# A change to a kernel

A Trainium2 kernel in raw Bass. Each change is traced through the code before it is run; then its result is given, and at the end why.

## The inputs

From the reference program:

~~~python
D_MODEL = 1024
BATCH = 1
SEQ = 256
DEPTH = 1
DEC_BATCH = 1
DEC_SEQ = 2048
PAST_LEN = 128
N_ATTN_HEADS = 4
QK_DIM = 64
V_DIM = 2 * QK_DIM
ATTN_WIDTH = N_ATTN_HEADS * V_DIM
QK_WIDTH = N_ATTN_HEADS * 2 * QK_DIM
N_FOURIER_GROUPS = 4
FOURIER_GROUP_DIM = 128
FOURIER_WIDTH = N_FOURIER_GROUPS * FOURIER_GROUP_DIM
MIX_WIDTH = ATTN_WIDTH + FOURIER_WIDTH
IN_WIDTH = 2 * QK_WIDTH + ATTN_WIDTH + FOURIER_WIDTH
D_FF = -(-8 * D_MODEL // (3 * 256)) * 256
ROPE_THETA = 10000.0
Q_BLOCK = 128
LN_EPS = 1e-5
ALPHA = (2 * DEPTH) ** 0.25
BETA = (8 * DEPTH) ** -0.25
N_MOD = 6
kernel_name = 'hymba_fnet_diffattn_deepnorm_encoder'
_drawn_inputs = setup_inputs
def setup_inputs(seed: int = 0) -> dict:
    key = jax.random.key(seed)
    ks = jax.random.split(key, 24)
    nrm = lambda k, shape, s: jax.random.normal(k, shape, jnp.float32) * s
    w_in = nrm(ks[4], (DEPTH, D_MODEL, IN_WIDTH), D_MODEL ** -0.5)
    v_scale = jnp.concatenate([jnp.ones((2 * QK_WIDTH,), jnp.float32),
                               jnp.full((ATTN_WIDTH,), BETA, jnp.float32),
                               jnp.ones((FOURIER_WIDTH,), jnp.float32)])
    w_in = w_in * v_scale
    return {
        'x_prompt': nrm(ks[0], (BATCH, SEQ, D_MODEL), 1.0),
        'x_sample': nrm(ks[1], (DEC_BATCH, DEC_SEQ, D_MODEL), 1.0),
        'c_prompt': nrm(ks[2], (BATCH, D_MODEL), 1.0),
        'c_sample': nrm(ks[3], (DEC_BATCH, D_MODEL), 1.0),
        'w_ada': nrm(ks[5], (DEPTH, D_MODEL, N_MOD * D_MODEL), 0.1 * D_MODEL ** -0.5),
        'b_ada': nrm(ks[6], (DEPTH, N_MOD * D_MODEL), 0.01),
        'w_in': w_in,
        'lambda_q1': nrm(ks[7], (DEPTH, QK_DIM), 0.1),
        'lambda_k1': nrm(ks[8], (DEPTH, QK_DIM), 0.1),
        'lambda_q2': nrm(ks[9], (DEPTH, QK_DIM), 0.1),
        'lambda_k2': nrm(ks[10], (DEPTH, QK_DIM), 0.1),
        'subln_g': 1.0 + nrm(ks[11], (DEPTH, V_DIM), 0.02),
        'w_fourier': nrm(ks[12], (DEPTH, N_FOURIER_GROUPS, FOURIER_GROUP_DIM, FOURIER_GROUP_DIM), FOURIER_GROUP_DIM ** -0.5),
        'w_out': nrm(ks[13], (DEPTH, MIX_WIDTH, D_MODEL), BETA * MIX_WIDTH ** -0.5),
        'ln1_g': 1.0 + nrm(ks[14], (DEPTH, D_MODEL), 0.02),
        'ln1_b': nrm(ks[15], (DEPTH, D_MODEL), 0.02),
        'w_gate': nrm(ks[16], (DEPTH, D_MODEL, D_FF), BETA * D_MODEL ** -0.5),
        'w_up': nrm(ks[17], (DEPTH, D_MODEL, D_FF), BETA * D_MODEL ** -0.5),
        'w_down': nrm(ks[18], (DEPTH, D_FF, D_MODEL), BETA * D_FF ** -0.5),
        'ln2_g': 1.0 + nrm(ks[19], (DEPTH, D_MODEL), 0.02),
        'ln2_b': nrm(ks[20], (DEPTH, D_MODEL), 0.02),
    }
def setup_inputs(seed=0):
    import zlib
    import numpy as np
    out = dict(_drawn_inputs(seed))
    spreads = {}
    factors = {'lambda_q1': 31.712,
     'lambda_k1': 49.64,
     'lambda_q2': 24.467,
     'lambda_k2': 38.392,
     'subln_g': 61.69,
     'ln1_g': 23.651,
     'ln1_b': 23.459,
     'ln2_g': 23.545,
     'ln2_b': 24.214,
     'w_gate': 4.852,
     'w_up': 4.733,
     'w_down': 4.731}
    for name, (base, spread) in spreads.items():
        noise = np.random.default_rng([zlib.crc32(name.encode()), seed]).standard_normal(out[name].shape)
        drawn = base * np.exp(spread * noise) if base else spread * noise
        out[name] = __import__('jax').numpy.asarray(drawn.astype(out[name].dtype))
    for name, factor in factors.items():
        out[name] = (out[name] * factor).astype(out[name].dtype)
    return out
~~~

## The kernel

This version passes the check below. Parts that the changes do not touch are left out, as marked.

~~~python
from contextlib import ExitStack
import math
import concourse.bass as bass
from concourse import mybir
F32 = mybir.dt.float32
F32R = mybir.dt.float32r
ALU = mybir.AluOpType
ACT = mybir.ActivationFunctionType
AX_X = mybir.AxisListType.X
P = 128
D = 1024
KD = D // P
PROMPT, SAMPLE = 256, 2048
PT, ST = PROMPT // P, SAMPLE // P
NT = PT + ST
# ... lines 16 to 21 left out
EPS = 1e-5
# ... lines 23 to 36 left out
    def sem(self, name):
        self.sems.append(self.nc.alloc_semaphore(f"{self.tag}_{name}"))
        return self.sems[-1]
# ... lines 40 to 68 left out
def project(nc, keep, x, cT, w_ada, b_ada, lam_in, mod_rows, w_in, w_hi, rope, qs_d, ks_d, v_d, up_d, fold_d, b0_d, mid_d, q_landed, k_first, stored):
    with ExitStack() as ctx:
# ... lines 71 to 77 left out
        stats, mv = s.sb("stats", [P, 2, 2, 6]), s.sb("mv", [P, 2, 4])
# ... lines 79 to 113 left out
        var_done, rstd_done, xn_done, tp_done = s.sem("var_done"), s.sem("rstd_done"), s.sem("xn_done"), s.sem("tp_done")
# ... lines 115 to 253 left out
        def _(act):
            def split_h(t):
# ... lines 256 to 258 left out
                nc.scalar.activation(h_hi[:, t % 2, :, :], h_raw[:], ACT.Copy).then_inc(hhi_done, 1)
            def split_qk(t):
# ... lines 261 to 263 left out
                nc.scalar.activation(qk_hi[:], qk_tp[:], ACT.Copy).then_inc(qkhi_done, 1)
            def split_w(n):
# ... lines 266 to 268 left out
                nc.scalar.activation(w_hi[:, k, at], place, ACT.Copy).then_inc(w_hi_done, 1)
# ... lines 270 to 274 left out
            nc.scalar.activation(h_hi[:, 0, 0:KD // 2, :], h_raw[:, 0:KD // 2, :], ACT.Copy).then_inc(hhi_half, 1)
            act.wait_ge(h_done, 1)
            nc.scalar.activation(h_hi[:, 0, KD // 2:, :], h_raw[:, KD // 2:, :], ACT.Copy).then_inc(hhi_done, 1)
            for n in range(10, SPLIT_AHEAD):
                split_w(n)
            for t in range(NT):
# ... lines 281 to 289 left out
                nc.scalar.activation(v_out[:], acc[:, 2, :], ACT.Copy).then_inc(v_done, 1)
# ... lines 291 to 295 left out
                nc.scalar.activation(u[:, t % 4, :], acc[:, 3, :], ACT.Copy).then_inc(u_done, 1)
        @block.gpsimd
        def _(pool):
            def rstd(t):
                pool.wait_ge(var_done, t + 1)
                nc.gpsimd.tensor_tensor(mv[:, t % 2, 3:4], mv[:, t % 2, 2:3], keep["minus_half"][:], ALU.pow).then_inc(rstd_done, 1)
# ... lines 302 to 436 left out
        def _(dve):
            half = QK // 2
            def norm(t):
# ... lines 440 to 444 left out
                nc.vector.bn_aggr(mv[:, slot, 0:2], stats[:, slot, :, :])
                dve.drain()
                nc.vector.tensor_scalar(mv[:, slot, 2:3], mv[:, slot, 1:2], EPS, None, ALU.add).then_inc(var_done, 1)
                dve.wait_ge(rstd_done, t + 1)
                nc.vector.tensor_scalar(x_in[:, slot, :], x_in[:, slot, :], mv[:, slot, 0:1], mv[:, slot, 3:4],
# ... lines 450 to 638 left out
def attention(nc, keep, w_hi, q_landed, k_first, left, qs_d, ks_d, v_d, att_d, ahead, up_d, tab_p, w_f, chan):
    with ExitStack() as ctx:
# ... lines 641 to 683 left out
        bound_done, var_done, zs_done = s.sem("bound_done"), s.sem("var_done"), s.sem("zs_done")
# ... lines 685 to 851 left out
        def _(act):
            def take(key):
                act.wait_ge(ring_full, place[key] + 1)
            def store_weights(C, item):
# ... lines 856 to 865 left out
                nc.scalar.activation(dst, src, ACT.Copy).then_inc(ring_read, 1)
            def exponential(N, mp, h):
# ... lines 868 to 873 left out
                if is_prompt(N):
                    act.wait_ge(bound_done, quad_of(N) - 1)
                    for i in range(4):
                        cols = slice(i * PROMPT, (i + 1) * PROMPT)
                        m = nc.scalar.activation(e[:, cols], sc[:, x % 3, cols], ACT.Exp, bias=bias[:, i:i + 1], scale=SC,
                                                 accum_out=total[:, quad_of(N) % 2, mp, i:i + 1])
                else:
                    m = nc.scalar.activation(e[:, h * HALF:(h + 1) * HALF], sc[:, x % 3, :], ACT.Exp, bias=bias[:, 0:1], scale=SC,
                                             accum_out=sums[:, N % 2, h, mp:mp + 1])
                m.then_inc(exp_done, 1)
            for N in range(LAST_STEP):
                C = N - 2
                for g in range(4):
                    for m in quads_with(turned_in, N) if g == 0 else ():
# ... lines 888 to 890 left out
                        nc.scalar.activation(o_sum[:, m % 2, :], o[:], ACT.Copy).then_inc(osum_done, 1)
                    for m in quads_with(turned_in, N) if g == 1 else ():
# ... lines 893 to 895 left out
                        nc.scalar.activation(y[:, m % 2, :, :], ring[:], ACT.Copy, scale=keep["lam_scale"][:, 0:1]).then_inc(ring_read, 1)
                    for m in quads_with(lambda m: turned_in(m) + 2, N) if g == 3 else ():
# ... lines 898 to 900 left out
                        nc.scalar.activation(f_raw[:, m % 2, :], ring[:], ACT.Copy, scale=keep["subln_g"][:, 0:1]).then_inc(ring_read, 1)
# ... lines 902 to 907 left out
        def _(pool):
            pool.wait_ge(ready, 1)
            def bounds(m):
                pool.wait_ge(ratio_done, last_of(m) + 1)
                if m >= 4:
                    pool.wait_ge(var_done, m - 3)
# ... lines 914 to 920 left out
            def squares(m):
                pool.wait_ge(ring_read, place["y", m] + 1)
                if m:
                    pool.wait_ge(var_done, m)
                nc.gpsimd.tensor_tensor(y2[:], y[:, m % 2], y[:, m % 2], ALU.mult).then_inc(y2_done, 1)
            def rescale(m):
                slot = m % 2
                pool.wait_ge(var_done, m + 1)
                nc.gpsimd.tensor_tensor(rstd[:, slot], var[:, slot], halves[:], ALU.pow)
# ... lines 930 to 956 left out
        def _(dve):
            projection_stored(dve)
            nc.vector.memset(halves[:], -0.5)
            nc.vector.memset(coef[:, 0, :], EPS)
# ... lines 961 to 1003 left out
            def variance(m):
# ... lines 1005 to 1019 left out
                nc.vector.tensor_scalar(var[:, slot], var[:, slot], 1e-30, None, ALU.max).then_inc(var_done, 1)
# ... lines 1021 to 1062 left out
def fourier_to_end(nc, keep, ahead, x, fold_d, b0_d, mid_d, up_d, tab_p, tab_s, signs, att_d, w_out, mod_rows, ln1_g, ln1_b, x1_d, h7_d,
                   a_d, dn7_d, out_d, w_gu, w_dn, ln2_g, ln2_b, y):
    with ExitStack() as ctx:
# ... lines 1066 to 1153 left out
        QUEUE = NT // 2
        UNITS = 3 * QUEUE
        STAGE = 7
        W_AT = ((14336, 15360, 16384), (23552, 24576, 25600), (18432, 19456, 26624), (28672, 7168, 8192),
                (29696, 30720, 31744), (33792, 34816, 11264), (12288, 13312, 21504))
        A_AT = (10240, 17408, 27648, 9216, 32768, 20480, 22528)
        W_FREE = ((0, 0, 0, 2), (0, 0, 0, 4), (2, 2, 1, 6), (2, 3, 3, 7), (4, 4, 4, 3), (5, 5, 6, 5), (7, 7, 7, 7))
        A_FREE = (0, 1, 2, 3, 5, 6, 7)
        PIECES = [(c, p, t) for c, ts in ((0, (0, 1, 2, 3)), (1, (0, 1, 2)), (2, (3,)), (2, (0, 1, 2))) for p in range(OPERANDS) for t in ts]
        stage = cut_plain(13824, 512, "i", i=STAGE)
        a_in = [plain[:, at + i * 512:at + (i + 1) * 512] for at in (0, 4096) for i in range(4)] + [ahead[:, i, :] for i in range(4)]
        SLOTS = len(a_in)
        SUM_PLACE = ((1, 1), (0, 1), (1, 0))
        outs = [cut_plain(at, 512, "c d", c=2, d=2) for at in (2048, 10240, 15360)]
        back = [cut_plain(at, D, "c", c=2) for at in (6144, 8192)]
        gate2 = plain[:, 12288:12288 + D]
        norm_g, norm_b = (plain[:, 13312 + i * D:13312 + (i + 1) * D] for i in range(2))
        mv = s.sb("mv", [P, 4, 7])
        stats2 = mv1
        raw_landed, io_landed, alt_landed = s.sem("raw_landed"), s.sem("io_landed"), s.sem("alt_landed")
        wsum_done = s.sem("wsum_done")
        whi_done, wlo_done = s.sem("whi_done"), s.sem("wlo_done")
        h_landed = [s.sem(f"h_landed{i}") for i in range(14)]
        hhi_done, hlo_pool, hlo_dve = s.sem("hhi_done"), s.sem("hlo_pool"), s.sem("hlo_dve")
        prod_done, x_done, silu_done = s.sem("prod_done"), s.sem("x_done"), s.sem("silu_done")
        part_taken = s.sem("part_taken")
        mult_done = s.sem("mult_done")
        a_stored = [s.sem("a_stored0"), s.sem("a_stored1")]
        dnt_landed, t_done, t_stored = s.sem("dnt_landed"), s.sem("t_done"), s.sem("t_stored")
        stage_landed = [s.sem(f"stage_landed{i}") for i in range(STAGE)]
        w2hi_done, w2lo_pool, w2lo_dve = s.sem("w2hi_done"), s.sem("w2lo_pool"), s.sem("w2lo_dve")
        asum_done, s_stored = s.sem("asum_done"), s.sem("s_stored")
        a2_landed = [s.sem(f"a2_landed{i}") for i in range(SLOTS)]
        a2hi_done, a2lo_done = s.sem("a2hi_done"), s.sem("a2lo_done")
        down_done, first_done, taken = s.sem("down_done"), s.sem("first_done"), s.sem("taken")
        back_landed = [s.sem("back_landed0"), s.sem("back_landed1")]
        out_stored = [s.sem(f"out_stored{i}") for i in range(3)]
        row2_landed, gate2_landed = s.sem("row2_landed"), s.sem("gate2_landed")
        joined, var_done, rstd_done, normed = s.sem("final_done"), s.sem("var_done"), s.sem("rstd_done"), s.sem("normed")
        y_done, y_pool = s.sem("y_done"), s.sem("y_pool")
        block = ctx.enter_context(nc.Block())
        def parts(step, first=0):
            for G in range(first, BLOCKS * PARTS):
                step(G // PARTS, G % PARTS, G)
        def place_of(F):
            return "io" if F == 2 else "alt" if F > 2 and F % 2 == 0 else "raw"
        def raw_rows(F, i):
            return {"io": io[:, i, :], "alt": alt[:, i, :], "raw": raw[:, i, :, :].rearrange("p h c -> p (h c)")}[place_of(F)]
        def raw_block(F, i, h):
            return raw_rows(F, i)[:, h * 512:(h + 1) * 512]
        def raw_ready(F):
            sem = {"io": io_landed, "alt": alt_landed, "raw": raw_landed}[place_of(F)]
            return sem, 32 * sum(place_of(f) == place_of(F) for f in range(F + 1))
        def sums_of(F):
            return (both, less) if F else (io[:, 0, :512], io[:, 0, 512:])
        def operand(F, j):
            both, less = sums_of(F)
            return (raw_block(F, 0, 0), less, raw_block(F, 1, 0), raw_block(F, 0, 1), raw_block(F, 1, 1), both, less)[j]
        def opens_next(b, part):
            return b < BLOCKS - 1 and part == PARTS - 2
        def closes(b, part):
            return b < BLOCKS - 1 and part == PARTS - 1
        END = PARTS * BLOCKS - 1
        def h_place(b, j):
            if b == 0:
                return j
            return ((7, 8), (5, 6))[b - 1][j] if j < 2 else h_place(b - 1, j - 2)
        def h_hi(b, j):
            return h_places[h_place(b, j)][0]
        def h_lo(b, j):
            return h_places[h_place(b, j)][1]
        def down_of(b, part):
            if b == 1 and part < PARTS - 3:
                return part
            return part + 6 if b == 2 and 2 <= part < 5 else None
        def chunk_of(b, j, q):
            return CHUNKS7 * b + PAIRS * j + q
        def on_vector(b, j):
            if b == 0:
# ... lines 1233 to 1323 left out
        def _(sp):
# ... lines 1325 to 1460 left out
                    sp.wait_ge(s_stored, 48 * (END + 1))
                k, n = FIRST_PAIR[c], pairs_in(u)
                sp.dma_start(a_in[r % SLOTS][:, 0:n * P], a_d[q, p, :, k:k + n, :].rearrange("p t z -> p (t z)")).then_inc(
                    a2_landed[r % SLOTS], 16)
            def store_out(u):
                c, q = divmod(u, QUEUE)
                sp.wait_ge(joined, 2 * (u + 1))
                sp.dma_start(out_d[c, q], outs[out_place(u)][:].rearrange("p c d z -> p (c d z)")).then_inc(stored_by(u)[0], 16)
            def load_back(u):
                c, q = divmod(u, QUEUE)
                if u < 2:
                    sp.wait_ge(wlo_done, OPERANDS * PHASES)
                    for i in range(2):
                        sp.wait_ge(a_stored[i], 64 * (END // 2 + 1 - i))
                        sp.wait_ge(x1_stored[i], 16 * NT // 2)
                    sp.wait_ge(s_stored, 48 * (END + 1))
                elif u < 2 * QUEUE + 2:
                    sp.wait_ge(joined, 2 * (u - 1))
                else:
                    sp.wait_ge(var_done, 2 * (u - 2 * QUEUE - 1))
                if c:
                    sp.wait_ge(*stored_by(u - QUEUE))
                    sp.dma_start(back[u % 2][:].rearrange("p c z -> p (c z)"), out_d[c - 1, q]).then_inc(back_landed[u % 2], 16)
                else:
                    for i in range(2):
                        sp.dma_start(back[u % 2][:, i, :], x1_d[FFN_ORDER[2 * q + i]]).then_inc(back_landed[u % 2], 16)
            def load_gate2(u):
                if u:
                    sp.wait_ge(joined, 2 * u)
                row = int(u % QUEUE != QUEUE - 1)
                sp.dma_start(gate2, mod_rows[row:row + 1, G2 * D:(G2 + 1) * D].to_broadcast([P, D])).then_inc(gate2_landed, 16)
            def rows_of_the_norm():
                for done in pieces_read():
                    sp.wait_ge(*done)
                sp.dma_start(norm_g, ln2_g.to_broadcast([P, D])).then_inc(row2_landed, 16)
                sp.dma_start(norm_b, ln2_b.to_broadcast([P, D])).then_inc(row2_landed, 16)
# ... lines 1497 to 1503 stand in the diff
            sp.dma_start(mid_raw, mid_d).then_inc(small_landed, 16)
            sp.dma_start(across_raw, signs[0:1, :]).then_inc(small_landed, 16)
            for i in range(2, CHUNKS):
                load_chunk(i)
                if i % 2 and i // 2 - 1 < KD:
                    load_wo(i // 2 - 1)
                if i == 8:
                    load_x(0)
                    load_gate(1)
                    sp.wait_ge(chan_done, 1)
                    sp.dma_start(norm1_b, ln1_b.to_broadcast([P, D])).then_inc(row1_landed, 16)
                if i == 12:
                    sp.wait_ge(chunk_used, PT + 1)
                    load_m(0)
                    load_m(1)
            sp.wait_ge(oplo_done, CHUNKS)
            sp.wait_ge(tablo_done, CHUNKS)
            sp.wait_ge(wo_lo_done, KD)
            load_gate(0)
            sp.dma_start(norm1_g, ln1_g.to_broadcast([P, D])).then_inc(row1_landed, 16)
            for r in range(NT - 1):
                if r == 10:
                    weights(0)
                if r + 2 < NT:
                    load_m(r + 2)
                if r == 16:
                    for c in (9, 10, 11, 12, 13, 4, 5):
                        hidden(0, c // PAIRS, c % PAIRS)
                if r + 1 < NT:
                    load_x(r + 1)
                if r == 15:
                    operands_stored(PT + TILES)
                    for c in range(4):
                        hidden(0, c // PAIRS, c % PAIRS)
                    weights(1)
                    for c in (6, 7, 8):
# ... lines 1540 to 1593 left out
            for u in range(UNITS):
                for r in range(SLOTS + OPERANDS * u, min(SLOTS + OPERANDS * (u + 1), OPERANDS * UNITS)):
# ... lines 1596 to 1600 left out
                if u + 1 < UNITS:
# ... lines 1602 to 1610 left out
            finish(UNITS - 2)
            finish(UNITS - 1)
            for i in range(3):
                sp.wait_ge(*stored_by(UNITS - 1 - i))
        @block.scalar
        def _(act):
            def split_chunk(i):
# ... lines 1618 to 1621 left out
                nc.scalar.activation(tab_hi[:, i % 2, :], tab_raw[i % 3], ACT.Copy).then_inc(tabhi_done, 1)
# ... lines 1623 to 1626 left out
                nc.scalar.activation(op_hi[:, i % 3, :], op_raw[i % 3], ACT.Copy).then_inc(ophi_done, 1)
            def split_wo(k):
                act.wait_ge(wo_landed[k % 2], 16 * (k // 2 + 1))
                nc.scalar.activation(wo_hi[:, k, :], wo_raw[:, k % 2, :], ACT.Copy).then_inc(wo_hi_done, 1)
            def split_sums(part):
# ... lines 1632 to 1634 left out
                for g in range(GROUPS):
                    nc.scalar.activation(sum_hi[:, g, :], bank[:, first_bank(part) + g, :], ACT.Copy).then_inc(shi_done, 1)
            def take_direct(part):
                for g in range(GROUPS):
# ... lines 1639 to 1641 left out
                    nc.scalar.activation(direct[:, g, :], bank[:, first_bank(part) + g, :], ACT.Copy).then_inc(direct_done, 1)
            def split_m(t):
# ... lines 1644 to 1648 left out
                nc.scalar.activation(m_hi[:, t % 2, HEADS:, :], f_of(t), ACT.Copy).then_inc(mhi_done, 1)
            def modulate(t):
# ... lines 1651 to 1655 left out
                for k in range(KD):
                    m = nc.scalar.activation(h2[:, t % 2, k, :], tp[:, k, :], ACT.Identity,
                                             bias=keep["mod"][:, 2 * KD + k, g:g + 1],
                                             scale=keep["mod"][:, 3 * KD + k, g:g + 1])
                m.then_inc(h2_done, 1)
            def moments1(t):
# ... lines 1662 to 1668 left out
                nc.scalar.activation(x1_n, rows, ACT.Copy, accum_out=at[:, 0:1])
                act.drain()
                nc.scalar.activation(at[:, 4:5], at[:, 0:1], ACT.Copy, scale=-1.0 / D)
# ... lines 1672 to 1674 left out
            def normalise1(t):
                act.wait_ge(rstd2_done, t + 1)
                nc.scalar.activation(x1_n[:], x1[:, t % 2, :], ACT.Identity, bias=mv1[:, 1, t % 2, 5:6],
                                     scale=mv1[:, 1, t % 2, 3:4]).then_inc(n2_done, 1)
            def split_w(F, j):
# ... lines 1680 to 1689 left out
                nc.scalar.activation(w_hi[:, j, :], operand(F, j), ACT.Copy).then_inc(whi_done, 1)
            def split_h(b, j):
# ... lines 1692 to 1703 left out
                for q in range(PAIRS):
                    act.wait_ge(*h_ready(b, PAIRS * j + q))
                    src = h_in(b, PAIRS * j + q).rearrange("p (k t) -> p k t", t=P)
                    nc.scalar.activation(h_hi(b, j)[:, :, q * P:(q + 1) * P], src, ACT.Copy).then_inc(hhi_done, 1)
            def copy_first(F, dst):
                act.wait_ge(prod_done, OPERANDS * F + 1)
                nc.scalar.activation(dst, part_bank(F, 0), ACT.Copy).then_inc(x_done, 1)
# ... lines 1711 to 1718 left out
                copy_first(2 * G, sils[G % 2][:, 0, 0, :])
            def silu(G, i, c):
                act.wait_ge(part_taken, (OPERANDS - 1) * 2 * G + 3 + A_ORDER.index((i, c)))
                tile = sils[G % 2][:, i, c, :]
                nc.scalar.activation(tile, tile, ACT.Silu).then_inc(silu_done, 1)
            def split_piece(m):
                c, p, t = PIECES[m]
                act.wait_ge(stage_landed[m % STAGE], 16 * (m // STAGE + 1))
                act.wait_ge(*piece_free(m))
                nc.scalar.activation(w2(p, t)[0], stage[:, m % STAGE, :], ACT.Copy).then_inc(w2hi_done, 1)
            def split_a2(u, p):
                act.wait_ge(*a2_ready(p, u))
                act.wait_ge(*a2_free(p, u))
                nc.scalar.activation(a2(p, u)[0], a2_raw(p, u), ACT.Copy).then_inc(a2hi_done, 1)
            def first_of_unit(u):
                act.wait_ge(down_done, OPERANDS * u + 1)
                if u < 2:
                    act.wait_ge(wlo_done, OPERANDS * PHASES)
                elif u < 2 * QUEUE + 2:
                    act.wait_ge(*stored_by(u - 2))
                elif u == 2 * QUEUE + 2:
                    for done in pieces_read():
                        act.wait_ge(*done)
                else:
                    act.wait_ge(*stored_by(u - 3))
                nc.scalar.activation(outs[out_place(u)][:, 0, 0, :], out_bank(OPERANDS * u), ACT.Copy).then_inc(first_done, 1)
            def moments(u, c):
                n = tile_number(u, c)
                tile, at, unused = out_row(u, c), mv[:, n % 4, :], back[u % 2][:, c, :]
                act.wait_ge(joined, 2 * (2 * QUEUE) + n + 1)
                nc.scalar.activation(unused, tile, ACT.Copy, accum_out=at[:, 0:1])
                act.drain()
                nc.scalar.activation(at[:, 4:5], at[:, 0:1], ACT.Copy, scale=-1.0 / D)
                act.drain()
                nc.scalar.activation(unused, tile, ACT.Square, bias=at[:, 4:5], accum_out=at[:, 1:2]).then_inc(var_done, 1)
            def normalise(u, c):
# ... lines 1755 to 1760 stand in the diff
                if i == 0:
                    act.wait_ge(chan_done, 1)
                    for tr in range(2):
                        nc.scalar.activation(chan_hi[:, tr, :], bank[:, 4 + tr, :], ACT.Copy).then_inc(chi_done, 1)
                if i == 1:
                    act.wait_ge(small_landed, 16 * 3)
                    nc.scalar.activation(across, across_raw, ACT.Copy).then_inc(signs_done, 1)
                    nc.scalar.activation(b0_hi, b0_raw, ACT.Copy).then_inc(b0hi_done, 1)
                    act.wait_ge(mid_summed, 1)
                    nc.scalar.activation(mid_hi[:], bank[:, 6, 0:2 * GROUPS].rearrange("p (g c) -> p g c", c=2), ACT.Copy).then_inc(midhi_done, 1)
                for part in (PROMPT_SET, 0, 1, 2):
                    if i == last_chunk(part) + 2:
                        split_sums(part)
                if i == last_chunk(PROMPT_SET) + 4:
                    for g in range(GROUPS):
                        act.wait_ge(mixed, g + 1)
                        nc.scalar.activation(f_p[:, g, :], bank[:, g, 0:PROMPT], ACT.Copy).then_inc(fp_done, 1)
                for part in (0, 2):
                    if i == last_chunk(part) + 4:
                        take_direct(part)
                if i % 2 and 0 <= i // 2 - 1 < KD:
                    split_wo(i // 2 - 1)
            split_m(0)
            split_m(1)
            split_sums(3)
            for t in range(1, NT - 1):
                if t + 1 < NT:
                    split_m(t + 1)
                for j in {14: (0, 1, 2, 3), 15: (4, 5, 6)}.get(t, ()):
                    split_w(0, j)
                if t == NT - 2:
                    split_h(0, 0)
                elif t >= 2:
                    modulate(t - 2)
                moments1(t - 1)
                if t == NT - 2:
# ... lines 1797 to 1842 left out
            for u in range(UNITS):
                c = pass_of(u)
                for j in range(OPERANDS):
                    if j == 0:
                        first_of_unit(u)
                    if u + 1 < UNITS:
# ... lines 1849 to 1859 left out
            for c in (1, 0):
                normalise(UNITS - 1, c)
        @block.gpsimd
        def _(pool):
# ... lines 1864 to 1875 left out
            def rstd1(t):
                pool.wait_ge(var1_done, t + 1)
                nc.gpsimd.tensor_tensor(mv1[:, 0, t % 2, 3:4], mv1[:, 0, t % 2, 2:3], keep["minus_half"][:],
                                        ALU.pow).then_inc(rstd1_done, 1)
            def rstd2(t):
                pool.wait_ge(var2_done, t + 1)
                nc.gpsimd.tensor_scalar(mv1[:, 1, t % 2, 2:3], mv1[:, 1, t % 2, 1:2], 1.0 / D, EPS, ALU.mult, ALU.add)
                pool.drain()
                nc.gpsimd.tensor_tensor(mv1[:, 1, t % 2, 3:4], mv1[:, 1, t % 2, 2:3], keep["minus_half"][:], ALU.pow)
# ... lines 1885 to 1892 left out
                if t >= 2:
                    pool.wait_ge(x1_stored[slot], 16 * (t // 2))
                    pool.wait_ge(n2_done, t - 1)
                nc.gpsimd.tensor_tensor(x1[:, slot, :], res[slot], norm1_g, ALU.mult)
                pool.drain()
                nc.gpsimd.tensor_tensor(x1[:, slot, :], x1[:, slot, :], norm1_b, ALU.add).then_inc(x1_done, 1)
            def split_w(F, j):
                pool.wait_ge(whi_done, OPERANDS * F + j + 1)
                nc.gpsimd.tensor_tensor(w_lo[:, j, :], operand(F, j), w_hi[:, j, :].bitcast(F32), ALU.subtract).then_inc(wlo_done, 1)
            def split_h(b, j):
                for q in range(PAIRS):
                    if q in on_vector(b, j):
                        continue
                    r = chunk_of(b, j, q)
                    pool.wait_ge(hhi_done, r + 1)
                    src = h_in(b, PAIRS * j + q).rearrange("p (k t) -> p k t", t=P)
                    cols = slice(q * P, (q + 1) * P)
                    nc.gpsimd.tensor_tensor(h_lo(b, j)[:, :, cols], src, h_hi(b, j)[:, :, cols].bitcast(F32), ALU.subtract).then_inc(hlo_pool, 1)
            def split_piece(m):
                c, p, t = PIECES[m]
                pool.wait_ge(w2hi_done, m + 1)
                hi, lo = w2(p, t)
                nc.gpsimd.tensor_tensor(lo, stage[:, m % STAGE, :], hi.bitcast(F32), ALU.subtract).then_inc(w2lo_pool, 1)
            def split_a2(u, p):
                pool.wait_ge(a2hi_done, OPERANDS * u + p + 1)
                hi, lo = a2(p, u)
                nc.gpsimd.tensor_tensor(lo, a2_raw(p, u), hi.bitcast(F32), ALU.subtract).then_inc(a2lo_done, 1)
            def rstd(u, c):
                n = tile_number(u, c)
                at = mv[:, n % 4, :]
                pool.wait_ge(var_done, n + 1)
                nc.gpsimd.tensor_scalar(at[:, 2:3], at[:, 1:2], 1.0 / D, EPS, ALU.mult, ALU.add)
                pool.drain()
                nc.gpsimd.tensor_tensor(at[:, 3:4], at[:, 2:3], at[:, 6:7], ALU.pow)
                pool.drain()
                nc.gpsimd.tensor_tensor(at[:, 5:6], at[:, 4:5], at[:, 3:4], ALU.mult).then_inc(rstd_done, 1)
            def last_rstd(u, c):
# ... lines 1930 to 1940 stand in the diff
                tile = out_row(u, c)
                nc.gpsimd.tensor_tensor(tile, tile, norm_g, ALU.mult)
                pool.drain()
                nc.gpsimd.tensor_tensor(tile, tile, norm_b, ALU.add).then_inc(y_pool, 1)
            nc.gpsimd.memset(mv[:, :, 6], -0.5)
            for i in range(CHUNKS):
                split_table(i)
                if i % 2 and 0 <= i // 2 - 1 < KD:
                    split_wo(i // 2 - 1)
            split_m(0)
            split_m(1)
            for t in range(NT - 1):
                if 2 <= t + 1 < NT:
                    split_m(t + 1)
                for j in {14: (0, 1, 2, 3), 15: (4, 5, 6)}.get(t, ()):
                    split_w(0, j)
                if t == NT - 2:
                    split_h(0, 0)
                rstd1(t)
                if t:
                    rstd2(t - 1)
                if t < NT - 2:
                    scale_and_shift(t)
            for j in (1, 2, 3, 4):
                split_h(0, j)
            rstd1(NT - 1)
            split_h(0, 5)
            split_h(0, 6)
            def step(b, part, G):
                F = 2 * G
                for j in range(OPERANDS):
                    split_w(F + 1, j)
                    if G == 0 and j == 5:
                        rstd2(NT - 2)
                for j in range(OPERANDS):
                    if G < END:
                        split_w(F + 2, j)
                    else:
                        for m in pieces_of(0, j, (0, 1, 2, 3)):
                            if not piece_on_vector(m):
                                split_piece(m)
                        split_a2(0, j)
                    if closes(b, part) and j < OPERANDS - 2:
                        split_h(b + 1, j + 2)
                    if G == 0 and j == 4:
                        rstd2(NT - 1)
                if opens_next(b, part):
                    split_h(b + 1, 0)
                    split_h(b + 1, 1)
            parts(step)
            for u in range(UNITS):
                c = pass_of(u)
                for j in range(OPERANDS):
                    if u + 1 < UNITS:
                        split_a2(u + 1, j)
                    if c < 2 and u % QUEUE == QUEUE - 1:
                        split_piece(piece_at(c + 1, j, 2))
                    if u == QUEUE + 1 + j:
# ... lines 1999 to 2005 stand in the diff
        def _(pe):
            def sums(i):
                part, k = chunk_place(i)
                base = first_bank(part)
                if k == 0:
                    if part == 0:
                        pe.wait_ge(clo_done, 2)
                    if part == 1:
                        pe.wait_ge(fp_done, GROUPS)
                    if part == 2:
                        pe.wait_ge(direct_done, GROUPS)
                    if part == 3:
                        pe.wait_ge(combined, 1)
                pe.wait_ge(tablo_done, i + 1)
                pe.wait_ge(oplo_done, i + 1)
                for g in range(GROUPS):
                    if part == 0 and k == 0 and g >= 2:
                        pe.wait_ge((midlo_done, mid_out)[g - 2], 1)
                    rows = slice(g * P, (g + 1) * P)
                    dst = bank[:, base + g, :]
                    stop = k == (PT - 1 if part == PROMPT_SET else 3)
                    nc.tensor.matmul(dst, op_hi[:, i % 3, rows], tab_hi[:, i % 2, :], start=(k == 0), stop=False)
                    nc.tensor.matmul(dst, op_hi[:, i % 3, rows], tab_lo[:, i % 2, :], start=False, stop=False)
                    if part == 0 and k == 0:
                        if g == 0:
                            pe.wait_ge(signs_done, 1)
                            pe.wait_ge(b0lo_done, 1)
                        nc.tensor.matmul(dst, b0_hi[:, rows], across, start=False, stop=False)
                        nc.tensor.matmul(dst, b0_lo[:, rows], across, start=False, stop=False)
                    m = nc.tensor.matmul(dst, op_lo[:, i % 3, rows], tab_hi[:, i % 2, :], start=False, stop=stop)
                m.then_inc(chunk_used, 1)
            def channels(dst, tr, g, hi, lo, start, stop):
                rows = slice(g * P, (g + 1) * P)
                nc.tensor.matmul(dst, chan_hi[:, tr, rows], hi, start=start, stop=False)
                nc.tensor.matmul(dst, chan_hi[:, tr, rows], lo, start=False, stop=False)
                return nc.tensor.matmul(dst, chan_lo[:, tr, rows], hi, start=False, stop=stop)
# ... lines 2042 to 2162 left out
            for u in range(UNITS):
                unit(u)
        @block.vector
        def _(dve):
# ... lines 2167 to 2203 left out
            def variance1(slot, src):
# ... lines 2205 to 2207 left out
                nc.vector.bn_aggr(mv1[:, 0, slot, 0:2], stats1[:])
                dve.drain()
                nc.vector.tensor_scalar(mv1[:, 0, slot, 2:3], mv1[:, 0, slot, 1:2], EPS, None, ALU.add).then_inc(var1_done, 1)
# ... lines 2211 to 2327 left out
                    dve.wait_ge(first_done, u + 1)
                dve.wait_ge(down_done, OPERANDS * u + p + 1)
                if p == 5:
                    nc.vector.tensor_tensor(c22, c22, src, ALU.add)
                dst, first = ((c12, c11), (c22, c12), (c11, c11), (c21, c22), (c12, c12), (c12, c12))[p - 1]
                nc.vector.tensor_tensor(dst, first, src, ALU.add).then_inc(taken, 1)
                dve.drain()
            def join(u, c):
                if c:
                    dve.wait_ge(*back_ready(u))
                    dve.wait_ge(*gate2_ready(u))
                tile = out_row(u, c)
                nc.vector.tensor_tensor(tile, tile, gate2, ALU.mult)
                dve.drain()
                if pass_of(u):
                    nc.vector.tensor_tensor(tile, tile, back[u % 2][:, c, :], ALU.add).then_inc(joined, 1)
                else:
                    nc.vector.scalar_tensor_tensor(tile, back[u % 2][:, c, :], ALPHA, tile, ALU.mult, ALU.add).then_inc(joined, 1)
            def shift(u, c):
                dve.wait_ge(normed, tile_number(u, c) + 1)
                dve.wait_ge(row2_landed, 32)
                tile = out_row(u, c)
                nc.vector.tensor_tensor(tile, tile, norm_g, ALU.mult)
                dve.drain()
                nc.vector.tensor_tensor(tile, tile, norm_b, ALU.add).then_inc(y_done, 1)
            def join_half(u, c, d):
                if (c, d) == (0, 0):
                    dve.wait_ge(*back_ready(u))
                    dve.wait_ge(*gate2_ready(u))
                half = outs[out_place(u)][:, c, d, :]
                cols = slice(d * 512, (d + 1) * 512)
                nc.vector.tensor_tensor(half, half, gate2[:, cols], ALU.mult)
                dve.drain()
                nc.vector.tensor_tensor(half, half, back[u % 2][:, c, cols], ALU.add).then_inc(joined, 1)
                dve.drain()
                nc.vector.bn_stats(stats2[:, c, d, :], half)
# ... lines 2364 to 2370 stand in the diff
                    for tr in range(2):
                        dve.wait_ge(chi_done, tr + 1)
                        nc.vector.tensor_tensor(chan_lo[:, tr, :], bank[:, 4 + tr, :], chan_hi[:, tr, :].bitcast(F32),
                                                ALU.subtract).then_inc(clo_done, 1)
                if i == 1:
                    dve.wait_ge(b0hi_done, 1)
                    nc.vector.tensor_tensor(b0_lo, b0_raw, b0_hi.bitcast(F32), ALU.subtract).then_inc(b0lo_done, 1)
                    dve.wait_ge(midhi_done, 1)
                    nc.vector.tensor_tensor(mid_lo[:], bank[:, 6, 0:2 * GROUPS].rearrange("p (g c) -> p g c", c=2),
                                            mid_hi[:].bitcast(F32), ALU.subtract).then_inc(midlo_done, 1)
                for part in (PROMPT_SET, 0, 1, 2):
                    if i == last_chunk(part) + 2:
                        split_sums(part)
                if i == 2:
                    dve.wait_ge(mid_mixed, 1)
                    nc.vector.tensor_copy(f_all[:, 0, :, 1, 0], bank[:, 7, 0:2 * GROUPS:2]).then_inc(mid_out, 1)
                if i == last_chunk(1) + 4:
                    combine(0)
            split_sums(3)
            combine(1)
            for t in range(NT - 2):
                if t >= 4 and t % 2 == 0:
                    operands(t - 4)
                residual1(t)
                if t == 14:
                    last_sum_w(0)
                normalise1(t)
                if t == 12:
                    dve.wait_ge(mlo_done, PT + 12)
                    sums_w(0)
            residual1(NT - 2)
            split_h(0, 0)
            dve.wait_ge(mlo_done, NT)
            sums_w(1)
            normalise1(NT - 2)
            operands(NT - 6)
# ... lines 2407 to 2452 left out
                multiply(G, 0)
                if 0 < G < END:
                    last_sum_w(F + 2)
                take_c21(F + 1, up)
                if G == 0:
                    sums_w(2)
                multiply(G, 1)
                if G == 1:
                    operands(NT - 2)
                beside(2)
                take_c22(F + 1, up)
                if G == 0:
                    last_sum_w(2)
                multiply(G, 2)
                beside(3)
                take_c12(F + 1, up)
                multiply(G, 3)
                sums_a(G)
                beside(4)
                if G == 0:
                    operands(NT - 4)
                if G == END:
                    beside(5)
                    beside(6)
                if opens_next(b, part):
                    split_h(b + 1, 0)
                    split_h(b + 1, 1)
            parts(step)
            for u in range(UNITS):
                c = pass_of(u)
                for j in range(OPERANDS):
                    if j:
                        take_product(u, j)
                    if c < 2 and u % QUEUE == QUEUE - 1:
                        for m in pieces_of(c + 1, j, (0, 1)):
                            split_piece(m)
# ... lines 2489 to 2495 stand in the diff
                            join_half(u, 1, 1)
                            variance(u, 1)
                        if j == 6:
                            join_half(u, 0, 1)
                            variance(u, 0)
                    else:
                        if u > 2 * QUEUE + 1 and j == 0:
                            shift(u - 2, 0)
                        if u > 2 * QUEUE and j == 4:
                            shift(u - 1, 1)
                        if j > 4:
                            join(u, 6 - j)
                    if u == UNITS - 1 and j == 0:
                        shift(u - 2, 0)
            for c in (1, 0):
                shift(UNITS - 1, c)
def layer(nc, a):
    def scratch(name, shape, dt=F32):
        return nc.dram_tensor(name, shape, dt, kind="Internal").ap()
    mod_rows = scratch("scr_mod_rows", [2, MOD])
    qs_d, ks_d = (scratch("scr_" + n, [HEADS, 2, MAPS, QK, NT * P]) for n in ("qs_d", "ks_d"))
    v_d = scratch("scr_v_d", [NT, P, 512])
    up_d = scratch("scr_up_d", [PT, P, 512])
    fold_d = scratch("scr_fold_d", [4, 4, P, 512])
    b0_d = scratch("scr_b0_d", [1, 512])
    mid_d = scratch("scr_mid_d", [P, 512])
    att_d = scratch("scr_att_d", [2, HEADS, P, NT * P])
    x1_d = scratch("scr_x1_d", [NT, P, D])
    a_d = scratch("scr_a_d", [NT // 2, OPERANDS, P, FT // 2, P])
    dn7_d = scratch("scr_dn7_d", [FT // 2, 4, P, 512])
    out_d = scratch("scr_out_d", [2, NT // 2, P, 2 * D])
    h7_d = scratch("scr_h7_d", [NT // BLOCK_TILES, OPERANDS, BLOCK_TILES // 2, P, 512])
    with ExitStack() as ctx:
        s = Scope(nc, ctx, "keep")
        keep = {
            "ident": s.sb("ident", [P, P]), "ones": s.sb("ones", [P, P]), "minus_half": s.sb("minus_half", [P, 1]),
# ... lines 2532 to 2556 left out
def constants():
# ... lines 2558 to 2567 left out
    scale = (SAMPLE * P) ** -0.5
    tab_s = np.zeros((4, SAMPLE // 4, SAMPLE // 4), np.float32)
    for par in range(2):
        turn = 2 * np.pi * (np.outer(j, 2 * j + par) % SAMPLE) / SAMPLE
        tab_s[2 * par], tab_s[2 * par + 1] = np.cos(turn) * scale, np.sin(turn) * scale
    tab_s[3, 0] = (1 - 2 * (j % 2)) * scale
    signs = np.stack([1 - 2 * (j % 2), 1 - 2 * (j // 2 % 2)]).astype(np.float32) * np.float32(scale)
# ... lines 2575 to 2611 left out
~~~

## The check

Each version is built for the chip and then run in the instruction-level simulator with its race detector on. The run must end, and the outputs must be finite and agree with the reference within bounds. A version can fail by a data race, a semaphore race, a deadlock, NaN or inf, wrong values, a read of memory that it has not written, or a refusal by the build. The simulator fills memory that was never written with NaN and refuses most reads of bytes that still belong to an earlier tile.

## Change 1, to the kernel above

~~~diff
--- before.py
+++ after.py
@@ -1497,7 +1497,7 @@
             def finish(u):
                 for c in (1, 0):
                     n = tile_number(u, c)
-                    sp.wait_ge(*((y_pool, 1) if n == NT - 3 else (y_done, n + (n < NT - 3))))
+                    sp.wait_ge(*((y_pool, n - NT + 5) if NT - 5 < n < NT - 2 else (y_done, n + 1 if n < NT - 4 else n - 1)))
                     sp.dma_start(y[FFN_ORDER[2 * (u - 2 * QUEUE) + c]], out_row(u, c)).then_inc(stored_by(u)[0], 16)
             load_chunk(1)
             sp.dma_start(b0_raw, b0_d).then_inc(small_landed, 16)
@@ -1755,6 +1755,9 @@
                 n = tile_number(u, c)
                 tile, at = out_row(u, c), mv[:, n % 4, :]
                 act.wait_ge(rstd_done, n + 1)
+                if u == UNITS - 1:
+                    nc.scalar.activation(at[:, 5:6], at[:, 4:5], ACT.Copy, scale=at[:, 3:4])
+                    act.drain()
                 nc.scalar.activation(tile, tile, ACT.Identity, bias=at[:, 5:6], scale=at[:, 3:4]).then_inc(normed, 1)
             for i in range(CHUNKS):
                 split_chunk(i)
@@ -1930,11 +1933,7 @@
                 n = tile_number(u, c)
                 at = mv[:, n % 4, :]
                 pool.wait_ge(var_done, n + 1)
-                nc.gpsimd.tensor_scalar(at[:, 2:3], at[:, 1:2], EPS, None, ALU.add)
-                pool.drain()
-                nc.gpsimd.tensor_tensor(at[:, 3:4], at[:, 2:3], at[:, 6:7], ALU.pow)
-                pool.drain()
-                nc.gpsimd.tensor_scalar(at[:, 5:6], at[:, 0:1], at[:, 3:4], -1.0, ALU.mult, ALU.mult).then_inc(rstd_done, 1)
+                nc.gpsimd.tensor_tensor(at[:, 3:4], at[:, 2:3], at[:, 6:7], ALU.pow).then_inc(rstd_done, 1)
             def scale_and_shift2(u, c):
                 pool.wait_ge(normed, tile_number(u, c) + 1)
                 pool.wait_ge(row2_landed, 32)
@@ -1999,7 +1998,8 @@
                         split_piece(piece_at(2, j, 3))
                     if u > 2 * QUEUE and j in (1, 2):
                         rstd(u - 1, 2 - j)
-            scale_and_shift2(UNITS - 2, 0)
+            for c in (1, 0):
+                scale_and_shift2(UNITS - 2, c)
             for c in (1, 0):
                 last_rstd(UNITS - 1, c)
         @block.tensor
@@ -2364,7 +2364,11 @@
             def variance(u, c):
                 n = tile_number(u, c)
                 dve.drain()
-                nc.vector.bn_aggr(mv[:, n % 4, 0:2], stats2[:, c, :, :]).then_inc(var_done, 1)
+                at = mv[:, n % 4, :]
+                nc.vector.bn_aggr(at[:, 0:2], stats2[:, c, :, :])
+                dve.drain()
+                nc.vector.tensor_scalar(at[:, 2:3], at[:, 1:2], EPS, None, ALU.add)
+                nc.vector.tensor_scalar(at[:, 4:5], at[:, 0:1], -1.0, None, ALU.mult).then_inc(var_done, 1)
             for i in range(CHUNKS):
                 split_op(i)
                 if i == 0:
@@ -2489,7 +2493,6 @@
                     if u == UNITS - 1:
                         if j == 3:
                             join_half(u, 0, 0)
-                            shift(u - 1, 1)
                         if j == 4:
                             join_half(u, 1, 0)
                         if j == 5:
~~~

### Trace

1. The hunks, in order.
 - `finish`: which semaphore and value (`y_pool` or `y_done`) SP awaits before storing tile n.
 - `normalise`: for `u == UNITS - 1`, ACT computes `at[:, 5:6]` from columns 4 and 3, then drains.
 - `last_rstd`: five Pool lines become one `pow`, column 2 to column 3, incrementing `rstd_done`.
 - Pool tail: `scale_and_shift2(UNITS - 2, c)` for c = 1 and 0; it touches `outs` and `y_pool`.
 - `variance`: DVE also writes columns 2 and 4 of `mv`; `var_done` moves to the last write.
 - DVE last unit: `shift(u - 1, 1)` at j = 3 is removed, and its `normed` and `row2_landed` waits go with it.

2. Numbers. NT = 18, QUEUE = 9, UNITS = 27. `tile_number` is left out, but `join(u, 6 - j)` takes c = 1 then c = 0, and `moments` waits `joined` at `2 * (2 * QUEUE) + n + 1`. Hence n = 2(u - 18) + (1 - c). Unit 24 holds tiles 12 and 13, unit 25 holds 14 and 15, unit 26 holds 16 and 17.

3. Do the `finish` counts match? DVE shifts tile 0 up to tile 13. Near the end, tile 11 is at u = 25 j = 0, tile 12 at u = 25 j = 4, and tile 13 at u = 26 j = 0, so `y_done` reaches 14. The final loop shifts tiles 16 and 17, giving 15 and 16. The new expression gives n + 1 for n < 14, n - 1 = 15 and 16 for tiles 16 and 17, and `y_pool` 1 and 2 for tiles 14 and 15. Pool produces tile 14 (c = 1) first. The counts agree.

4. Can the Pool tail hang? It waits `normed` 15, then 16. ACT needs `rstd_done` 15 and 16 for these, and Pool issues `rstd(25, 1)` and `rstd(25, 0)` at u = 26, j = 1 and 2, before the tail. The old tail already waited for `normed` 16 before `last_rstd`. No cycle arises. Pool's two passes over a tile keep `pool.drain()` between them, and the operands are SBUF.

5. Are the new statistics in place when read? For tile 16 the slot is 16 % 4 = 0. DVE drains after `bn_aggr`, then two `tensor_scalar`s read columns 1 and 0 and write columns 2 and 4, which are disjoint. The VectorE queue is strict FIFO and the second instruction carries `var_done`. Pool waits for `var_done` 17, reads column 2 and column 6 (filled by `memset(mv[:, :, 6], -0.5)`), and writes column 3. ACT waits for `rstd_done` 17, writes column 5 and drains before using it as bias. The value is (-mean) * rstd, as before. The drain matters, since the Trainium skill's VectorE page reports that a ScalarE accumulator output used as the next operation's `scale` is read stale with no semaphore between.

6. Could DVE's new writes overtake earlier users of slots 0 and 1? Those are tiles 12 and 13. Before writing, DVE has run `shift(24, 1)` (`normed` 13) and `shift(24, 0)` (`normed` 14). Each comes after Pool's rstd chain and ACT's read of columns 3 and 5. That closes for both slots.

7. What did the removed shift order? Its wait was `dve.wait_ge(normed, 15)` at u = 26, j = 3. The important semaphore is `var_done`, which has two producers: ACT in `moments` for units 18 to 25 (values 1 to 16), and DVE in `variance` for unit 26 (values 17 and 18). Pool's waits on it are `pool.wait_ge(var_done, n + 1)`: 15 and 16 for tiles 14 and 15 in `rstd`, then 17 and 18.
 With the old wait, DVE could reach `variance(26, 1)` at j = 5 only after `normalise(25, 1)`. That needs `rstd_done` 15, which Pool gives only after its `var_done` 15 wait. So tile 14's ACT increment and Pool's wait for it came before any DVE increment.

8. Does another wait on DVE's path still give that order? The path through unit 26 is as follows.
 - j = 0, `shift(24, 0)`: `normed` 14, tile 13 only.
 - `take_product`: `first_done` 27 and `down_done` 26 * 7 + p + 1. `first_done` 27 comes from `first_of_unit(26)`, which heads ACT's j = 0 for that unit.
 - `join_half(26, 0, 0)`: `back_ready(26)` and `gate2_ready(26)`. `load_back(26)` waits `var_done` at 2 * (26 - 18 - 1) = 14, tiles 12 and 13. `load_gate2(26)` waits `joined` 52, which is DVE's own count.
 - `variance(26, 1)`: only drains before its increment.
 None of these names tile 14's or 15's `moments`.

9. Could PE carry the order? Unit 26's operands come from `split_a2(u + 1, j)` on Pool, issued at u = 25 (and for u = 26 there is no u + 1). The `pe` waits of `unit` are left out, but the split work for unit 26 ends before Pool reaches `rstd(25, 1)`. No printed edge leads from Pool's waits at u = 26 back to DVE before j = 5.

10. Where do ACT's `moments(25, c)` stand? The calls are in left-out lines. If both stood before `first_of_unit(26)`, `first_done` 27 would order ACT's increments ahead of DVE's. `moments(25, 0)` needs `joined` 52, given only at DVE's u = 25, j = 6, and Pool asks for those results at u = 26, j = 1 and 2. That fits placement inside unit 26, after `first_of_unit(26)`.
 Even with early placement, Pool's own waits for 15 and 16 at u = 26 are still not ordered before DVE's increments.

11. Following the values: after `moments(24, 0)`, `var_done` is 14. DVE, held by the waits of step 8, may add 1 through `variance(26, 1)` and another through `variance(26, 0)`. Pool's wait for 15 or 16 can then be met by DVE increments while ACT is still computing tile 14 or 15. Pool would read an unfinished column 1. The same wait can be met by different increments. In a typical run ACT may well be first, but the order no longer follows from any printed wait.

12. Does the new Pool order repair this? `scale_and_shift2(25, 1)` waits `normed` 15 on Pool, after the two `rstd` calls, and protects only the later waits for 17 and 18. It does not hold DVE.

13. Weighing. The counts, the new statistics and the slot reuse close. The fault met first is the unordered pair of `var_done` producers opened by removing `shift(u - 1, 1)`. A race detector should report it as a semaphore race, ahead of any data race on `mv` column 1 that could follow. The remaining doubt is the left-out placement of `moments` and the left-out PE waits. The forecast is a semaphore race on `var_done` in the last unit.

Verdict before the run: it fails with a semaphore race (chance of passing: 22 in 100).

### Result

The version failed with a semaphore race.

~~~text
SemaphoreRace: DVE (I-32819) increments semaphore 228:tail_var_done from 16 to 17 and is not ordered after Pool (I-18154)'s wait for it >= 15, which can be met by Activation (I-16298) (incremented it to 15) and also by this update: on hardware the wait may pass after either.
~~~

## Trying a fix

Steps 7 and 11 found this fault: DVE's update from 16 to 17 is `variance(26, 1)`, Pool's wait for 15 is `rstd(25, 1)`, and Activation's update to 15 is tile 14's `moments`. DVE must again wait for `normed` 15 before `var_done`, while `shift(25, 1)` stays on Pool.

~~~diff
--- before.py
+++ after.py
@@ -2363,4 +2363,5 @@
                 nc.vector.bn_stats(stats2[:, c, d, :], half)
             def variance(u, c):
+                dve.wait_ge(normed, NT - 3)
                 n = tile_number(u, c)
                 dve.drain()
~~~

`NT - 3` is 15. Tile 14's normalisation follows Pool's `rstd_done` 15 and so its wait for `var_done` 15, which now precedes both DVE updates. For Pool's wait for 16, the passing version had the same edge from `normed` 15, likely with ACT's update to 16 before it. The wait stood at j = 3 and now stands at j = 5, so a new cycle is unlikely. The remaining risk is a fault hidden in the moved statistics or the Pool tail. Chance of passing: 88 in 100.

The patched version passed the check.

The run confirms that the restored order closes the reported race; the patched version was not run on a chip. The patch cures the fault but adds more order than needed: DVE again waits for ACT's `normed` 15, at j = 5 instead of j = 3, which gives up part of the freedom the change gained. A separate semaphore for `variance` and `last_rstd` would avoid that. The edge for the wait for 16 rests on left-out call sites.

## Why change 1 failed

An increment that a wait did not count is safe when it is ordered after the wait, or after the increments that the wait counted; it races when it is ordered after neither and the wait can also be met by it. The rule is how the race check treats a wait for at least a count. Before the change, DVE's wait for `normed` 15 inside `shift(u - 1, 1)` put both of its `var_done` increments after Pool's wait for 15.

On a chip, an early pass would let Pool read an unfinished `at[:, 1:2]`. Whether DVE can really run ahead of ACT's `moments` depends on left-out call sites, so harm is unclear. It is not run.

The trace in hindsight. The forecast was right. Steps 7 and 8 decided it and hold. Steps 9 and 10 rested on left-out PE waits and on a guess at where `moments(25, c)` stands. The failing run settles that nothing left out orders DVE's increment after Pool's wait for 15, or after the increments which that wait counted. The patched version passed with a wait for `normed` 15 alone, so the check wanted no further edge for Pool's wait for 16. Step 10 drew too little from early placement: `first_done` 27 would then have put DVE's increments after those that Pool's waits counted, which is safe even without an order after the waits themselves. As the race was reported, tile 14's `moments` cannot stand before `first_of_unit(26)` if `take_product` waits as step 8 reads it; its exact place stays left out. The wait for 16 was exposed in the failing version too: Pool's wait for 16 and ACT's increment to 16 each come later on their engine than the wait for 15 and the increment to 15, and DVE's increment was ordered after neither of those.

To carry over. When a change removes a block from one engine, list its waits and check whether one of them held back that engine's increments of a semaphore that another engine also increments.
